# A change to a kernel

A Trainium2 kernel in raw Bass. Each change is traced through the code before it is run; then its result is given, and at the end why.

## The inputs

From the reference program:

~~~python
D_MODEL = 1024
BATCH = 1
SEQ = 1024
DEPTH = 1
CHUNK = 64
HEAD_DIM = 64
PLE_DIM = 256
EPS = 1e-6
A_HEADS = 8
A_KV_HEADS = 2
A_GROUP = A_HEADS // A_KV_HEADS
A_WINDOW = 128
A_BAND_CHUNKS = A_WINDOW // CHUNK
A_WIDTH = A_HEADS * HEAD_DIM
A_QKV = (A_HEADS + 2 * A_KV_HEADS) * HEAD_DIM
B_HEADS = 16
B_HEAD_DIM = 64
B_WIDTH = B_HEADS * B_HEAD_DIM
B_GROUPS = 2
B_STATE = 128
B_CONV = 4
B_XBC = B_WIDTH + 2 * B_GROUPS * B_STATE
B_IN = B_WIDTH + B_XBC + B_HEADS
C_HEADS = 8
C_WIDTH = C_HEADS * HEAD_DIM
C_LEFT_CHUNKS = 8
C_BAND_CHUNKS = C_LEFT_CHUNKS + 1
C_REL_FUTURE = CHUNK - 1
C_REL_PAST = 256
C_REL_SIZE = C_REL_FUTURE + C_REL_PAST + 1
C_QKV = 3 * C_WIDTH
MIX_WIDTH = A_WIDTH + B_WIDTH + C_WIDTH
IN_WIDTH = A_QKV + B_IN + C_QKV
PEER_HEADS = 8
PEER_KEYS = 128
PEER_EXPERTS = PEER_KEYS * PEER_KEYS
PEER_KEY_DIM = 256
PEER_TOPK = 16
PEER_TOKEN_BLOCK = 128
kernel_name = "hybrid_stream_swa_ssd_chunkrel_peer"
~~~

The reference program's inputs, by name, type and shape:

~~~text
x: float32 [1, 1024, 1024]
p: float32 [1, 1, 1024, 256]
mix_norm: float32 [1, 1024]
w_in: float32 [1, 1024, 4880]
a_q_norm: float32 [1, 64]
a_k_norm: float32 [1, 64]
a_sinks: float32 [1, 8]
a_out_norm: float32 [1, 512]
b_conv_w: float32 [1, 4, 1536]
b_conv_b: float32 [1, 1536]
b_dt_bias: float32 [1, 16]
b_a_log: float32 [1, 16]
b_d: float32 [1, 16]
b_out_norm: float32 [1, 1024]
c_q_norm: float32 [1, 64]
c_k_norm: float32 [1, 64]
c_rel_bias: float32 [1, 8, 320]
c_out_norm: float32 [1, 512]
w_out: float32 [1, 2048, 1024]
ffn_norm: float32 [1, 1024]
peer_w_query: float32 [1, 1024, 2048]
peer_sub_keys: float32 [1, 8, 2, 128, 128]
peer_u: float32 [1, 16384, 1024]
peer_v: float32 [1, 16384, 1024]
ple_norm: float32 [1, 1024]
ple_w_gate: float32 [1, 1024, 1024]
ple_w_proj: float32 [1, 256, 1024]
~~~

## The kernel

This version passes the check below. Parts that the changes do not touch are left out, as marked.

~~~python
from contextlib import ExitStack
import numpy as np
import concourse.bass as bass
from concourse import mybir
F32 = mybir.dt.float32
U32 = mybir.dt.uint32
ALU = mybir.AluOpType
ACT = mybir.ActivationFunctionType
AX = mybir.AxisListType
P = 128
SEQ, D = 1024, 1024
TILES = SEQ // P
DCH = D // P
CHUNK, HD = 64, 64
# ... lines 15 to 19 left out
B_WIDTH, B_HEADS, B_GROUPS, B_CONV = 1024, 16, 2, 4
B_HALF = B_WIDTH // B_GROUPS
# ... lines 22 to 30 left out
PH, PK, PKD, TOPK = 8, 128, 256, 16
KK = PH * TOPK
GT = 2
GROUPS = TILES // GT
NG = GT * P
RW, UNIT, WCH = 3, 512, 4
RU, RV, Q = 8, 8, 4
# ... lines 38 to 43 left out
PART = 2 * TOPK
SEG_PARTS = 4
# ... lines 46 to 63 left out
    at = [((i + 0.5) / len(steps), n, i) for n, steps in enumerate(lists) for i in range(len(steps))]
# ... lines 65 to 75 left out
    for n, (_, t) in enumerate(c_items(g, half)):
# ... lines 77 to 150 left out
    turned = [[("y_t", "b", t, half) for half in range(2)] for t in tiles_of(g)]
    mixed = [("y_t", which, t, 0) for which in "ac" for t in tiles_of(g)]
# ... lines 153 to 166 left out
PACE = dict(n1=9.0, n1_t=1.2, p=7.5, p_sum=2.0, root=4.0, a_k=0.7, a_turn=1.2, c_turn=1.2, a_s=4.2, a_t=1.0, a_v=0.7, a_o=4.0, c_s=3.0,
            c_u=1.0, c_v=0.8, c_o=3.5, x=1.5, x_conv=5.4, dt=1.8, dt_soft=2.5, cs=0.4, z=7.5, y_n=8.0, b_seg=1.4, b_turn=5.0, b_cb=1.6,
            b_off=14.7, b_diag=3.0, b_state=2.6, z_gate=4.5, y_t=1.4, b_n=10.0, o=7.5, n2=14.0, n2_t=1.2, q_t=1.2, q_s=1.2)
# ... lines 170 to 218 left out
    for g, (begin, end) in zip(range(1, GROUPS), FRONT_SPANS):
        steps = front_steps(g) + query_steps(g, range(QUERY_UNITS))
        cost = np.cumsum([PACE.get(st[0], 0.2) for st in steps])
        n, first, last = begin, slot_time(begin), slot_time(end)
# ... lines 223 to 248 left out
class Bank:
    def __init__(self, place, before, waits, begin, done):
        self.place, self.n, self.waits, self.begin, self.done = place, before, waits, begin, done
class BankPlan:
    def __init__(self):
        self.filled, self.copied, self.banks, self.used = {}, {}, {}, {}
        self.last, self.held, self.turn = {}, {}, 0
    def take(self, key, pool, width, copies, counted=True, hold=False):
# ... lines 257 to 261 left out
        begin = self.copied.get(name, 0)
        self.banks[key] = Bank(name, self.filled.get(name, 0), waits, begin, begin + copies)
        self.filled[name] = self.filled.get(name, 0) + counted
        self.copied[name] = begin + copies
# ... lines 266 to 305 left out
        elif kind in ("a_s", "c_s"):
# ... lines 307 to 319 left out
        elif kind in ("g_mm", "g_ple") and at[1] == 0:
            plan.take((kind, at[0]), pool, 2, 1, hold=(kind == "g_ple" and at[0] == LAST))
        elif kind in singles:
# ... lines 323 to 331 left out
class Trunk:
    def __init__(self, nc, ctx, io):
# ... lines 334 to 337 left out
        self.bank = plan.banks
# ... lines 339 to 343 left out
        self.ps = ctx.enter_context(nc.psum_tensor("ps", [P, 8, 512], F32))
# ... lines 345 to 354 left out
        self.mix_gain, self.out_gain, self.ple_gain, self.qk_gain, self.sink, rows, taps, self.conv_bias, wdt = self.const_parts()
        self.rows = rows.rearrange("p (j h) -> p j h", h=B_HEADS)
        self.taps = taps.rearrange("p (c j) -> p c j", j=B_CONV)
        self.wdt = wdt.rearrange("p (c n) -> p c n", n=B_HEADS)
# ... lines 359 to 373 left out
        self.from_start = sb("from_start", [P, HB])
# ... lines 375 to 403 left out
        self.xend = cut(7168, 1024)
# ... lines 405 to 416 left out
        self.y_b = arena(2048, 2048).rearrange("p (t n) -> p t n", n=B_WIDTH)
# ... lines 418 to 466 left out
        self.after = dram("after", (SEQ, D))
        self.cs_rows = dram("cs_rows", (GT * B_HEADS, P))
# ... lines 469 to 483 left out
        self.filled = {p: sem(f"filled_{p}") for p in used}
        self.copied = {p: sem(f"copied_{p}") for p in used}
# ... lines 486 to 515 left out
        at, parts = 0, []
# ... lines 517 to 551 left out
def sync_program(nc, sp, k, io):
    x = io["x"][0]
    rows = lambda ap, t: ap[t * P:(t + 1) * P, :]
    pitch = C_NEAR + P
    every = k.c_bias_all.rearrange("q (h m) -> q h m", h=C_HEADS)
    def filled(key):
        b = k.bank[key]
        sp.wait_ge(k.filled[b.place], b.n + 1)
    def copied(key):
        b = k.bank[key]
        sp.wait_ge(k.copied[b.place], b.done)
# ... lines 563 to 572 left out
    def load_x(t):
        sp.dma_start(k.x_in[:, t % 2, :], rows(x, t)).then_inc(k.x_here[t % 2], 16)
    def load_c_bias(g, i):
        sp.dma_start(k.c_bias[:, i % 2, C_FAR:], k.c_bias_all[:, i * C_NEAR:(i + 1) * C_NEAR]).then_inc(k.bias_in[i % 2], 16)
    def begin():
# ... lines 578 to 598 left out
    def before_out(g):
        copied(("y_t", "b", g * GT + GT - 1, 1))
        for lt in range(GT):
            sp.dma_start(k.h_of(g * GT + lt), rows(x, g * GT + lt)).then_inc(k.h_in[lt], 16)
# ... lines 603 to 605 left out
    def keep_tiles(g):
        for t in filter(through_hbm, tiles_of(g)):
            sp.wait_ge(k.un_full, t + 1)
            sp.dma_start(rows(k.stream, t), k.h_of(t)).then_inc(k.h_out, 16)
# ... lines 610 to 614 left out
    def seg_rows(t):
        sp.wait_ge(k.cs_out, 16)
        src = k.cs_rows[t * B_HEADS:(t + 1) * B_HEADS, :].rearrange("h l -> (h l)").partition_broadcast(P)
        sp.dma_start(k.seg_early[t].rearrange("p b n -> p (b n)"), src).then_inc(k.seg1_in if t else k.seg0_in, 16)
    def stream_in(t):
# ... lines 620 to 624 left out
        sp.dma_start(k.tile_io[:, t % 2, :], rows(k.stream, t)).then_inc(k.tile_here, 16)
# ... lines 626 to 630 left out
    def gate_tile(t):
        if t:
            filled(("g_p", t - 1))
        sp.dma_start(k.p_tok, rows(io["p"][0, 0], t)).then_inc(k.p_in, 16)
        if t < LAST - KEPT:
# ... lines 636 to 638 left out
            sp.dma_start(k.hg[:, t % 2, :], rows(k.after, t)).then_inc(k.hg_in[t % 2], 16)
    def store(t):
        if t < LAST:
            sp.wait_ge(k.g_done, t + 1)
            sp.dma_start(rows(k.out, t), k.sum_of(t)).then_inc(k.stored, 16)
            return
        for half in range(2):
            sp.wait_ge(k.g_done, t + 1 + half)
            sp.dma_start(rows(k.out, t)[:, half_of(half)], k.hg[:, t % 2, half_of(half)]).then_inc(k.stored, 16)
    begin()
    for step in whole_program(LATER["SP"]):
# ... lines 650 to 673 left out
        elif kind == "y_t" and at[0] == "b" and at[1] % GT == GT - 1 and at[2]:
# ... lines 675 to 679 left out
        elif kind == "add" and at[0] < LAST - KEPT:
            sp.wait_ge(k.sum_full, at[0] + 1)
            sp.dma_start(rows(k.after, at[0]), k.tile_io[:, at[0] % 2, :]).then_inc(k.after_out, 16)
# ... lines 683 to 692 left out
def gpsimd_program(nc, pool, k, io):
# ... lines 694 to 716 left out
    def gather_u(n):
# ... lines 718 to 726 left out
        row, here, _ = k.u_slot(n)
        nc.gpsimd.indirect_dma_start(row, None, io["peer_u"][0],
                                     bass.IndirectOffsetOnAxis(ap=k.idx_u[:, t % 2, j:j + 1], axis=0)).then_inc(here, 16)
    def gather_v(n):
        m, r = divmod(n, PART)
        column = r % Q * (PART // Q) + r // Q
        if r == 0:
            b = k.bank["rows", m]
# ... lines 735 to 739 left out
        row, here, _ = k.v_slot(n)
# ... lines 741 to 748 left out
def scalar_program(nc, act, k):
    chain = Chain(act, k.act_link)
    act_fn = nc.scalar.activation
    def filled(key):
        b = k.bank[key]
        act.wait_ge(k.filled[b.place], b.n + 1)
        return b, k.place[b.place], k.copied[b.place]
    def copied(key):
        b = k.bank[key]
        act.wait_ge(k.copied[b.place], b.done)
    def root(mean, width):
        return act_fn(mean, mean, ACT.Sqrt, bias=k.eps[:, 0:1], scale=1.0 / width)
    def n1(g):
# ... lines 762 to 764 left out
        if g == 0:
            chain.link(act_fn(k.ms[:, 0:1], k.eps[:], ACT.Sqrt, bias=k.eps[:, 0:1], scale=1.0))
# ... lines 767 to 771 left out
        for lt in range(GT):
            act.wait_ge(k.n1_rs, GT * g + lt + 1)
            act_fn(k.xn[:, lt, :], k.x_in[:, lt, :], ACT.Copy, scale=k.ms[:, lt:lt + 1]).then_inc(k.xn_full, 1)
    def a_bias(g):
# ... lines 776 to 781 left out
        for i in range(A_HEADS):
            slope = float(np.float32(2.0 ** (-8.0 * (i + 1) / A_HEADS)))
            act_fn(k.a_bias[:, i, :], k.dist[:], ACT.Copy, scale=slope).then_inc(k.a_bias_full, 1)
# ... lines 785 to 789 left out
    def project(g, unit, half):
        if half == 0:
            return
        for lt, t in enumerate(tiles_of(g)):
            _, ps, copied_ = filled(("p", g, unit, lt))
            if unit == "akv":
                squares(g, unit, lt, ps[:, 0:P], P, copied_)
                act_fn(k.kn_a[:, lt, :], ps[:, 0:P], ACT.Copy).then_inc(copied_, 1)
                act_fn(k.v_a[:, t % 3, :], ps[:, P:2 * P], ACT.Copy).then_inc(copied_, 1)
            elif unit == "aq":
                squares(g, unit, lt, ps, UNIT, copied_)
                act_fn(k.qn_a[:, lt].rearrange("p a s d -> p s a d"), ps.rearrange("p (s a d) -> p s a d", s=2, d=HD),
                       ACT.Copy).then_inc(copied_, 1)
            elif unit == "cv":
                act_fn(k.v_c[:, t % 6, :], ps, ACT.Copy).then_inc(copied_, 1)
            elif unit in ("ck", "cq"):
                squares(g, unit, lt, ps, UNIT, copied_)
                act_fn(k.cn[:, "kq".index(unit[1]), lt, :], ps, ACT.Copy).then_inc(copied_, 1)
            else:
                act_fn(k.q[:, lt, :], ps, ACT.Copy).then_inc(copied_, 1)
    def head_roots(g, kind):
        last = k.sq_no[g, "aq" if kind == "a" else kind, GT - 1]
        act.wait_ge(k.sq_sum, last + 1)
        at, n = dict(a=(0, 20), ck=(20, 16), cq=(36, 16))[kind]
        root(k.hm[:, at:at + n], HD).then_inc(k.rooted, 1)
    def gains():
        act.wait_ge(k.qk_ready, 2)
    def a_k(g):
        if g == 0:
            gains()
        _, ps, copied_ = filled(("a_k", g))
        for lt, t in enumerate(tiles_of(g)):
            act_fn(k.kT_a[:, t % 3, :], ps[:, lt * P:(lt + 1) * P], ACT.Copy, scale=k.qk_gain[:, 1:2]).then_inc(copied_, 1)
    def a_turn(t):
        _, ps, copied_ = filled(("a_turn", t))
        lt = t % GT
        act_fn(k.qT_a[:, :, lt * P:(lt + 1) * P], ps.rearrange("p (a n) -> p a n", n=P), ACT.Copy, scale=k.qk_gain[:, 0:1]).then_inc(copied_, 1)
    def c_turn(t, kind):
        _, ps, copied_ = filled(("c_turn", t, kind))
        lt = t % GT
        dst, gain = ((k.kT_c[:, :, t % 6, :], k.qk_gain[:, 3:4]) if kind == "ck" else
                     (k.qT_c[:, :, lt * P:(lt + 1) * P], k.qk_gain[:, 2:3]))
        act_fn(dst, ps.rearrange("p (a n) -> p a n", n=P), ACT.Copy, scale=gain).then_inc(copied_, 1)
    def a_s(t, p):
# ... lines 834 to 836 left out
        for side in range(2):
            i = p + 4 * side
            part = k.a_logits[:, o % 2, side, 0:n]
            act_fn(part, part, ACT.Exp, bias=k.a_neg[:, lt, i:i + 1], scale=-1.0, accum_out=k.a_sum[:, lt, i:i + 1]).then_inc(k.a_p_full, 1)
    def copy_turned(key, no, n):
        _, ps, copied_ = filled(key)
        act_fn((k.pT_a if key[0] == "a_t" else k.pT_c)[:, no % 2, 0:n, :], ps[:, 0:n * P].rearrange("p (k n) -> p k n", n=P), ACT.Copy).then_inc(copied_, 1)
    def a_o(t):
        act.wait_ge(k.se_full, t + 1)
        part = k.a_sink[:, t % GT, :]
        act_fn(part, part, ACT.Exp, scale=-1.0).then_inc(k.se_exp, 1)
    def c_s(g, half, n):
# ... lines 849 to 852 left out
        act_fn(part, part, ACT.Exp, bias=k.c_neg[:, lt, i:i + 1], scale=-1.0, accum_out=k.c_sum[:, lt, i:i + 1]).then_inc(k.c_p_full, 1)
    def x_copy(g, c):
        _, ps, copied_ = filled(("x", g, c))
# ... lines 856 to 862 left out
        act_fn(raw[:, 0:B_CONV - 1], k.hist[:, c, :], ACT.Copy).then_inc(k.raw_full, 1)
        act_fn(raw[:, B_CONV - 1:], ps[:, 0:NG], ACT.Copy).then_inc(copied_, 1)
        act_fn(k.xbc[:, c, :], ps[:, 0:NG], ACT.Identity, scale=k.taps[:, c, B_CONV - 1:B_CONV],
               bias=k.conv_bias[:, c:c + 1]).then_inc(copied_, 1)
        act.wait_ge(k.raw_full, o + 1)
        act_fn(k.hist[:, c, :], ps[:, NG - B_CONV + 1:NG], ACT.Copy).then_inc(copied_, 1)
# ... lines 869 to 871 left out
    def dt_soft(g):
        if g == 0:
            act.wait_ge(k.consts_in, 16)
            act_fn(k.rows[:, 1, :], k.rows[:, 1, :], ACT.Exp).then_inc(k.rows_ready, 1)
        act.wait_ge(k.dt_soft, g + 1)
        chain.link(act_fn(k.soft[:, 1, :], k.soft[:, 1, :], ACT.Exp, scale=-1.0))
        act_fn(k.soft[:, 1, :], k.soft[:, 1, :], ACT.Ln, bias=1.0).then_inc(k.dt_exp, 1)
    def cs(g):
        b, ps, copied_ = filled(("cs", g))
        n = GT * B_HEADS
        act_fn(k.cs[:], ps[:, 0:n], ACT.Copy).then_inc(copied_, 1)
        if g == 0:
            act_fn(k.csT[:], ps[0:n, P:2 * P], ACT.Copy).then_inc(copied_, 1)
        act_fn(k.from_start[:], ps[:, 0:n], ACT.Exp).then_inc(copied_, 1)
# ... lines 886 to 888 left out
    def z(t, u):
        _, ps, copied_ = filled(("z", t, u))
        act_fn(k.z_of(t // GT)[:, t % GT, u * UNIT:(u + 1) * UNIT], ps, ACT.Copy).then_inc(copied_, 1)
    def y_n(g):
# ... lines 893 to 901 left out
        for i, part in enumerate(parts):
            act_fn(part, part, ACT.Copy, scale=k.ms[:, 2 + i:3 + i]).then_inc(k.yn_full, 1)
    def b_seg_part(t, i):
        g, lt = divmod(t, GT)
        b, ps, copied_ = filled(("b_seg", t, i))
        if i == 0 and lt == 0:
            act.wait_ge(k.pv_done, k.pv_no["c_v", g, 1, len(c_units(g, 1)) - 1] + 1)
        elif i == 0:
            filled(("b_diag", t - 1, 1))
        heads = B_HEADS // SEG_PARTS
        for j in range(heads):
            hd = i * heads + j
            at = lt * B_HEADS + hd
            last = act_fn(k.seg[:, hd, :], ps[:, j * P:(j + 1) * P], ACT.Relu, bias=k.cs[:, at:at + 1], scale=-1.0)
        last.then_inc(copied_, 1)
        if i == SEG_PARTS - 1:
            act.wait_ge(copied_, b.done)
            act_fn(k.seg, k.seg, ACT.Exp, scale=-1.0).then_inc(k.seg_exp, 1)
    def b_seg(t):
        act.wait_ge(k.seg1_in if t else k.seg0_in, 16)
        lt, seg = t % GT, k.seg_of(t)
        for hd in range(B_HEADS):
            at = lt * B_HEADS + hd
            last = act_fn(seg[:, hd, :], seg[:, hd, :], ACT.Relu, bias=k.cs[:, at:at + 1], scale=-1.0)
# ... lines 926 to 931 stand in the diff
    def z_silu(g):
        for t in tiles_of(g):
            for u in range(2):
                copied(("z", t, u))
        act_fn(k.z_of(g), k.z_of(g), ACT.Silu).then_inc(k.z_full, 1)
    def b_n(t, n):
        act.wait_ge(k.gated, t + n)
        if t >= GT:
            act.wait_ge(k.bn_full, t)
        at = 6 + t % GT
        for i in range(n):
            lt = t % GT + i
            chain.link(act_fn(k.z_of(t // GT)[:, lt, :], k.y_b[:, lt, :], ACT.Square, accum_out=k.ms[:, at + i:at + i + 1]))
        root(k.ms[:, at:at + n], B_WIDTH).then_inc(k.bn_root, 1)
        act.wait_ge(k.bn_rs, norm_no(t) + 1)
        for i in range(n):
            y = k.y_b[:, t % GT + i, :]
            act_fn(y, y, ACT.Copy, scale=k.ms[:, at + i:at + i + 1]).then_inc(k.bn_full, 1)
    def n2(t, n):
        g = t // GT
        for lt in range(t % GT, t % GT + n):
            copied(("o", g, 1, lt))
        for i in range(t, t + n):
            chain.link(act_fn(k.un[:, i % GT, :], k.h_of(i), ACT.Square, accum_out=k.rs[:, i:i + 1]))
        root(k.rs[:, t:t + n], D).then_inc(k.n2_root, 1)
    def hold(t):
        copied(("o", t // GT, 1, 0))
        act.wait_ge(k.after_out, 16 * (t - 1))
        act_fn(k.tile_io[:, t % 2, :], k.h_of(t), ACT.Copy).then_inc(k.tile_held, 1)
    def n2_t(t, half):
        _, ps, copied_ = filled(("n2_t", t, half))
        lt = t % GT
        act_fn(k.uT[:, 4 * half:4 * half + 4, lt * P:(lt + 1) * P], ps.rearrange("p (c n) -> p c n", n=P), ACT.Copy).then_inc(copied_, 1)
    def q_t(t, u):
        _, ps, copied_ = filled(("q_t", t, u))
        act_fn(k.qT[:, t % GT, :], ps, ACT.Copy).then_inc(copied_, 1)
    def q_s(t, u):
        _, ps, copied_ = filled(("q_s", t, u))
        if t >= 2:
            act.wait_ge(k.scores_taken, (t - 2) * PH + 2 * u + 2)
        act_fn(k.scores[:, t % 2, 2 * u:2 * u + 2, :], ps.rearrange("p (h n) -> p h n", h=2), ACT.Copy).then_inc(copied_, 1)
    def g_exp(kk):
# ... lines 974 to 976 left out
        chain.link(act_fn(k.negbest[:], k.best[:, 0:1], ACT.Copy, scale=-1.0))
        act_fn(k.gexp[:], k.best[:], ACT.Exp, bias=k.negbest[:, 0:1], accum_out=k.gsum[:, 0:1]).then_inc(k.gexp_full, 1)
    def turn_f(kk, part):
        if part == 0:
# ... lines 981 to 983 left out
            act_fn(k.top_f[:], k.top_i[:], ACT.Copy).then_inc(k.top_f_full, 1)
        elif part == 1:
            act.wait_ge(k.pair_full, kk + 1)
            act_fn(k.pair_f[:], k.pair_i[:].rearrange("p a b -> p (a b)"), ACT.Copy).then_inc(k.pair_f_full, 1)
        else:
            par, at = kk // PH % 2, kk % PH * TOPK
            act.wait_ge(k.rows_full, kk + 1)
            if kk >= 2 * PH:
                _, here, count = k.u_slot((kk - 2 * PH + 1) * TOPK - 1)
                act.wait_ge(here, count)
            act_fn(k.idx_u[:, par, at:at + TOPK], k.row_f[:, par, at:at + TOPK], ACT.Copy).then_inc(k.idx_full, 1)
    def g_gate(kk):
        act.wait_ge(k.gsum_full, kk + 1)
        at = kk % PH * TOPK
        if kk >= 2 * PH:
            act.wait_ge(k.weights_full, (kk - 2 * PH) // 2 + 1)
        act_fn(k.gates[:, kk // PH % 2, at:at + TOPK], k.gexp[:], ACT.Copy, scale=k.gsum[:, 0:1]).then_inc(k.gates_full, 1)
# ... lines 1001 to 1004 left out
    def w_turn(m):
        _, ps, copied_ = filled(("w_turn", m))
        act_fn(k.wT[:], ps[:, 0:PART], ACT.Copy).then_inc(copied_, 1)
    def rows_of_values(m):
        _, ps, copied_ = filled(("rows", m))
        if m >= 2:
            _, here, count = k.v_slot((m - 1) * PART - 1)
            act.wait_ge(here, count)
        act_fn(k.idx_v[:, m % 2, :], ps[:, 0:PART], ACT.Copy).then_inc(copied_, 1)
    def copy_scaled(key, dst, gains):
        _, ps, copied_ = filled(key)
        for c in range(4):
            act_fn(dst[:, c, :], ps[:, c * P:(c + 1) * P], ACT.Copy, scale=gains[:, c:c + 1]).then_inc(copied_, 1)
    def n1_t(t, half):
        four = slice(4 * half, 4 * half + 4)
        copy_scaled(("n1_t", t, half), k.uT[:, four, t % GT * P:(t % GT + 1) * P], k.mix_gain[:, four])
    def y_t(which, t, half):
        at = dict(a=0, b=4 + 4 * half, c=12)[which]
        copy_scaled(("y_t", which, t, half), k.yT[:, at:at + 4, t % GT * P:(t % GT + 1) * P], k.out_gain[:, at:at + 4])
    def g_t(t, half):
        four = slice(4 * half, 4 * half + 4)
        copy_scaled(("g_t", t, half), k.fT[:, four, :], k.ple_gain[:, four])
    spread = k.spread[:, 32:].rearrange("k (b c q m) -> k b c q m", b=2, c=EDGE, q=Q)
    def spread_weights(b):
# ... lines 1029 to 1033 left out
        for s in range(Q):
            own = slice(s * PART, (s + 1) * PART)
            src = k.wT[own, :].rearrange("k (q c) -> k c q", q=Q)[:, b % 2 * EDGE:(b % 2 + 1) * EDGE, :]
            act_fn(spread[own, b % 2, :, :, s], src, ACT.Copy).then_inc(k.spread_full, 1)
# ... lines 1038 to 1046 left out
        chain.link(act_fn(k.g_square, k.sum_of(t), ACT.Square, accum_out=k.g_ms[:, 0:1]))
        root(k.g_ms[:, 0:1], D).then_inc(k.g_root, 1)
    def g_p(t):
        _, ps, copied_ = filled(("g_p", t))
        act_fn(k.p_T, ps[:, 0:PLE].rearrange("p (c n) -> p c n", n=P), ACT.Copy).then_inc(copied_, 1)
    def g_sig(t):
        b, ps, copied_ = filled(("g_mm", t))
# ... lines 1054 to 1056 left out
        if t < LAST:
            act_fn(k.gate, ps, ACT.Sigmoid, scale=k.g_ms[:, 0:1]).then_inc(copied_, 1)
            return
        for half in range(2):
            act.wait_ge(k.filled[b.place], b.n + 1 + half)
            act_fn(k.gate[:, half_of(half)], ps[:, half_of(half)], ACT.Sigmoid, scale=k.g_ms[:, 0:1]).then_inc(copied_, 1)
    act.wait_ge(k.consts_made, 6)
    for step in whole_program(LATER["ACT"]):
# ... lines 1065 to 1075 left out
            a_turn(*at)
        elif kind == "c_turn":
            c_turn(*at)
        elif kind == "a_s":
            a_s(*at)
        elif kind == "a_t":
            copy_turned(step, k.pv_no["a_v", at[0], at[1]], 2 * min(at[0] + 1, 2))
        elif kind == "a_o":
            a_o(*at)
        elif kind == "c_s":
            c_s(*at)
        elif kind == "c_u":
            copy_turned(step, k.pv_no["c_v", at[0], at[1], at[2]], len(c_units(at[0], at[1])[at[2]]))
        elif kind == "x":
            x_copy(*at)
        elif kind == "x_silu":
            x_silu(*at)
        elif kind == "dt_soft":
            dt_soft(*at)
        elif kind == "cs":
            cs(*at)
        elif kind == "z":
            z(*at)
        elif kind == "y_n":
# ... lines 1100 to 1105 stand in the diff
            z_silu(*at)
        elif kind == "b_n":
            b_n(*at)
        elif kind == "n2":
            n2(*at)
        elif kind == "n2_t":
            n2_t(*at)
        elif kind == "hold":
            hold(*at)
        elif kind == "q_t":
            q_t(*at)
        elif kind == "q_s":
            q_s(*at)
        elif kind == "g_exp":
            g_exp(*at)
        elif kind == "turn_f":
            turn_f(*at)
        elif kind == "g_gate":
            g_gate(*at)
        elif kind == "gelu":
            gelu(*at)
        elif kind == "n1_t" and by_scalar("n1_t", at[0]):
            n1_t(*at)
        elif kind == "y_t" and by_scalar("y_t", at[1]):
            y_t(*at)
        elif kind == "g_t" and by_scalar("g_t", at[0]):
            g_t(*at)
        elif kind == "rows":
# ... lines 1134 to 1144 left out
def vector_program(nc, dve, k):
    chain = Chain(dve, k.dve_link)
    tt, ts, stt = nc.vector.tensor_tensor, nc.vector.tensor_scalar, nc.vector.scalar_tensor_tensor
    heads = lambda ap, d=HD: ap.rearrange("p (h d) -> p h d", d=d)
    spread_heads = lambda ap, n: ap.unsqueeze(2).broadcast_to([P, n, HD])
    by_tile = lambda ap: ap.rearrange("p (t h) -> p t h", h=B_HEADS)
    row_of = lambda j: k.rows[:, j:j + 1, :].broadcast_to([P, GT, B_HEADS])
    def filled(key):
        b = k.bank[key]
        dve.wait_ge(k.filled[b.place], b.n + 1)
        return b, k.place[b.place], k.copied[b.place]
    def copied(key):
        b = k.bank[key]
        dve.wait_ge(k.copied[b.place], b.done)
    def make_c_bias():
# ... lines 1160 to 1162 left out
        chain.link(ts(k.ext[:, 0:far], k.head_row[:, REL_SIZE - 1:REL_SIZE].broadcast_to([C_HEADS, far]), 1.0, None, ALU.mult))
        rest = C_NEAR + P - far - REL_SIZE
        chain.link(ts(k.ext[:, far + REL_SIZE:], k.head_row[:, 0:1].broadcast_to([C_HEADS, rest]), 1.0, None, ALU.mult))
        ts(k.ext, k.ext, k.head_row[:, REL_SIZE - 1:REL_SIZE], -1.0, ALU.subtract, ALU.mult).then_inc(k.ext_made, 1)
    def make_a_bias():
        dve.wait_ge(k.a_dist, 1)
        other = k.cand.rearrange("p a b -> p (a b)")
        chain.link(ts(other, k.dist[:], -1.0, None, ALU.mult))
        chain.link(tt(k.dist[:], k.dist[:], other, ALU.max))
# ... lines 1172 to 1175 left out
    def scale_gains():
        dve.wait_ge(k.consts_in, 16)
        for j in (0, 2):
            ts(k.qk_gain[:, j:j + 1], k.qk_gain[:, j:j + 1], -HD ** -0.5, None, ALU.mult).then_inc(k.qk_ready, 1)
        ts(k.sink, k.sink, -1.0, None, ALU.mult).then_inc(k.sink_turned, 1)
# ... lines 1181 to 1183 left out
    def n1_t(t, half):
        if t == 0 and half == 0:
            dve.wait_ge(k.consts_in, 16)
        _, ps, copied_ = filled(("n1_t", t, half))
        lt = t % GT
        tt(k.uT[:, 4 * half:4 * half + 4, lt * P:(lt + 1) * P], ps.rearrange("p (c n) -> p c n", n=P),
           k.mix_gain[:, 4 * half:4 * half + 4].unsqueeze(2).broadcast_to([P, 4, P]), ALU.mult).then_inc(copied_, 1)
    def square_sums(g, unit):
        for lt in range(GT):
            b = k.bank["p", g, unit, lt]
            at, n = dict(akv=(lt * 10 + 8, 2), aq=(lt * 10, 8), ck=(20 + lt * 8, 8), cq=(36 + lt * 8, 8))[unit]
            dve.wait_ge(k.copied[b.place], b.begin + 1)
            o = k.sq_no[g, unit, lt]
            nc.vector.tensor_reduce(k.hm[:, at:at + n], heads(k.sq[:, o % 2, 0:n * HD]), axis=AX.X, op=ALU.add).then_inc(k.sq_sum, 1)
    def head_roots(g, kind):
        dve.wait_ge(k.rooted, k.root_no["root", g, kind] + 1)
        at, n = dict(a=(0, 20), ck=(20, 16), cq=(36, 16))[kind]
        chain.link(nc.vector.reciprocal(k.hm[:, at:at + n], k.hm[:, at:at + n]))
        for lt in range(GT):
            if kind == "a":
                for unit in ("akv", "aq"):
                    copied(("p", g, unit, lt))
                part = k.kn_a[:, lt, :].rearrange("p (h d) -> p h d", d=HD)
                tt(part, part, spread_heads(k.hm[:, lt * 10 + 8:lt * 10 + 10], 2), ALU.mult).then_inc(k.hn_full, 1)
                part = k.qn_a[:, lt].rearrange("p a s d -> p s a d")
                scale = k.hm[:, lt * 10:lt * 10 + 8].rearrange("p (s a) -> p s a", s=2).unsqueeze(3).broadcast_to([P, 2, 4, HD])
                tt(part, part, scale, ALU.mult).then_inc(k.hn_full, 1)
            else:
                copied(("p", g, kind, lt))
                part = heads(k.cn[:, "kq".index(kind[1]), lt, :])
                tt(part, part, spread_heads(k.hm[:, at + lt * 8:at + lt * 8 + 8], 8), ALU.mult).then_inc(k.hn_full, 1)
    def a_s(t, p):
        _, ps, copied_ = filled(("a_s", t, p))
# ... lines 1217 to 1223 left out
        for side in range(2):
            i = p + 4 * side
            nc.vector.tensor_tensor_reduce(
                out=k.a_logits[:, o % 2, side, 0:n], in0=ps[:, side * 512:side * 512 + n], in1=k.a_bias[:, i, 2 * P - n:],
                scale=1.0, scalar=k.sink[:, i:i + 1], op0=ALU.add, op1=ALU.min, accum_out=k.a_neg[:, lt, i:i + 1]).then_inc(copied_, 1)
    def a_o(t):
# ... lines 1230 to 1232 left out
        tt(k.a_sink[:, lt, :], k.sink[:], k.a_neg[:, lt, :], ALU.subtract).then_inc(k.se_full, 1)
# ... lines 1234 to 1236 left out
        chain.link(tt(total, total, k.a_sink[:, lt, :], ALU.add))
# ... lines 1238 to 1240 left out
        tt(heads(k.y_a[:, lt, :]), heads(k.place[b.place]), spread_heads(total, A_HEADS), ALU.mult).then_inc(k.copied[b.place], 1)
# ... lines 1242 to 1246 left out
    def c_s(g, half, no):
        _, ps, copied_ = filled(("c_s", g, half, no))
# ... lines 1249 to 1253 left out
        nc.vector.tensor_tensor_reduce(
            out=k.c_logits[:, o % 2, 0:n], in0=ps[:, 0:n], in1=k.c_bias[:, i % 2, C_KEYS - n:], scale=1.0, scalar=-NEG,
            op0=ALU.add, op1=ALU.min, accum_out=k.c_neg[:, lt, i:i + 1]).then_inc(copied_, 1)
    def c_o(g, half):
# ... lines 1258 to 1262 left out
        for lt in range(GT):
            ins = tt(heads(k.y_c[:, lt, half * 256:(half + 1) * 256]), heads(k.place[b.place][:, lt * 256:(lt + 1) * 256]),
                     spread_heads(k.c_sum[:, lt, half * 4:half * 4 + 4], 4), ALU.mult)
            ins.then_inc(k.copied[b.place], 1)
    def x_conv(g, c):
# ... lines 1268 to 1270 left out
        for j in range(B_CONV - 1):
            ins = stt(a, k.raw[:, c % 2, j:j + NG], k.taps[:, c, j:j + 1], a, ALU.mult, ALU.add)
# ... lines 1273 to 1275 left out
    def dt(g):
        _, ps, copied_ = filled(("dt", g))
        if g == 0:
            dve.wait_ge(k.consts_in, 16)
        tt(by_tile(k.soft[:, 0, :]), by_tile(ps[:, 0:GT * B_HEADS]), row_of(0), ALU.add).then_inc(copied_, 1)
    def dt_soft(g):
        copied(("dt", g))
        chain.link(ts(k.soft[:, 2, :], k.soft[:, 0, :], 0.0, None, ALU.max))
        stt(k.soft[:, 1, :], k.soft[:, 2, :], 2.0, k.soft[:, 0, :], ALU.mult, ALU.subtract).then_inc(k.dt_soft, 1)
        dve.wait_ge(k.dt_exp, g + 1)
        tt(k.dt[:], k.soft[:, 1, :], k.soft[:, 2, :], ALU.add).then_inc(k.dt_done, 1)
        dve.wait_ge(k.dt_done, g + 1)
        if g == 0:
            dve.wait_ge(k.rows_ready, 1)
        if g >= 2:
            filled(("b_seg", g * GT - 1, SEG_PARTS - 1))
        stt(by_tile(k.dtA[:]), by_tile(k.dt[:]), -1.0, row_of(1), ALU.mult, ALU.mult).then_inc(k.dtA_full, 1)
    def cs(g):
        b, ps, copied_ = filled(("cs", g))
        n = GT * B_HEADS
        dve.wait_ge(copied_, b.begin + (3 if g else 4))
        tt(k.to_end[:], ps[:, 2 * P:2 * P + n], k.cs[:], ALU.subtract).then_inc(copied_, 1)
    def of_heads(table, t, c):
        at = t % GT * B_HEADS + c * 8
        return spread_heads(table[:, at:at + 8], 8)
    def b_turn(t, c):
# ... lines 1302 to 1308 stand in the diff
        tt(heads(k.cbm, P), heads(ps[:, 2 * P:4 * P], P), k.tri[:].unsqueeze(1).broadcast_to([P, B_GROUPS, P]), ALU.mult).then_inc(copied_, 1)
    def b_off(t, c):
        g, o = t // GT, t * B_GROUPS + c
        b, ps, copied_ = filled(("b_off", t, c))
# ... lines 1313 to 1319 stand in the diff
            copied(("b_cb", t))
        part = k.seg_of(t)[:, c * 8:c * 8 + 8, :]
        tt(part, part, k.cbm[:, c * P:(c + 1) * P].unsqueeze(1).broadcast_to([P, 8, P]), ALU.mult).then_inc(k.m_full, 1)
        dve.wait_ge(copied_, b.done)
        copied(("b_turn", t, c))
        y = k.y_b[:, t % GT, cols]
        tt(y, y, k.xend[:, cols], ALU.add).then_inc(k.off_added, 1)
        dve.wait_ge(k.off_added, o + 1)
        tt(heads(k.xend[:, cols]), heads(k.xdt[:, cols]), of_heads(k.to_end, t, c), ALU.mult).then_inc(k.xend_full, 1)
    def b_diag(t, c):
        _, ps, copied_ = filled(("b_diag", t, c))
        y = k.y_b[:, t % GT, c * B_HALF:(c + 1) * B_HALF]
        tt(y, ps, y, ALU.add).then_inc(copied_, 1)
    def b_state(t, c):
        _, ps, copied_ = filled(("b_state", t, c))
        dve.wait_ge(k.state_full, t * B_GROUPS + c + 1)
        part = k.state[:, c * B_HALF:(c + 1) * B_HALF]
        tt(part, ps, part, ALU.add).then_inc(copied_, 1)
    def z_gate(t):
        dve.wait_ge(k.z_full, t // GT + 1)
        for c in range(B_GROUPS):
            copied(("b_diag", t, c))
        y = k.y_b[:, t % GT, :]
        tt(y, y, k.z_of(t // GT)[:, t % GT, :], ALU.mult).then_inc(k.gated, 1)
    def y_t(which, t, half):
        _, ps, copied_ = filled(("y_t", which, t, half))
        lt = t % GT
        at = dict(a=0, b=4 + 4 * half, c=12)[which]
        tt(k.yT[:, at:at + 4, lt * P:(lt + 1) * P], ps.rearrange("p (c n) -> p c n", n=P),
           k.out_gain[:, at:at + 4].unsqueeze(2).broadcast_to([P, 4, P]), ALU.mult).then_inc(copied_, 1)
    def o_half(g, c, lt):
        _, ps, copied_ = filled(("o", g, c, lt))
        dve.wait_ge(k.h_in[lt], 16 * (g + 1))
        h = k.h_of(g * GT + lt)[:, c * UNIT:(c + 1) * UNIT]
        tt(h, ps, h, ALU.add).then_inc(copied_, 1)
# ... lines 1355 to 1358 left out
    def n2(t, n):
# ... lines 1360 to 1366 left out
        for lt in range(t % GT, t % GT + n):
            stt(k.un[:, lt, :], k.h_of(g * GT + lt), k.rs[:, g * GT + lt:g * GT + lt + 1], k.gain_row[:], ALU.mult, ALU.mult).then_inc(k.un_full, 1)
# ... lines 1369 to 1374 left out
    def top(kk, step):
# ... lines 1376 to 1387 left out
        elif step == 2:
            dve.wait_ge(k.scores_taken, kk + 1)
            chain.link(tt(k.cand, k.top[:, 0, :].unsqueeze(2).broadcast_to([P, TOPK, TOPK]),
# ... lines 1391 to 1401 left out
        elif step == 4:
# ... lines 1403 to 1405 left out
            chain.link(tt(k.hot[:], k.pair_f[:].unsqueeze(2).broadcast_to([P, 2 * TOPK, TOPK]),
# ... lines 1407 to 1409 left out
            chain.link(tt(by_side, by_side, k.top_f[:].unsqueeze(2).broadcast_to([P, 2, TOPK, TOPK]), ALU.mult))
            chain.link(nc.vector.tensor_reduce(k.halves[:], by_side, axis=AX.X, op=ALU.add))
        else:
            par, at = kk // PH % 2, kk % PH * TOPK
            if kk >= 2 * PH:
                b = k.bank["rows", (kk - 2 * PH) // 2]
                dve.wait_ge(k.filled[b.place], b.n + 1)
                dve.wait_ge(k.idx_full, kk - 2 * PH + 1)
            stt(k.row_f[:, par, at:at + TOPK], k.halves[:, 0, :], float(PK), k.halves[:, 1, :], ALU.mult, ALU.add).then_inc(k.rows_full, 1)
# ... lines 1419 to 1421 left out
    def keep_un(t):
# ... lines 1423 to 1431 left out
        stt(k.un_ps, k.tile_io[:, t % 2, :], k.rs[:, t:t + 1], k.gain_row[:], ALU.mult, ALU.mult).then_inc(k.un_kept, 1)
    def dot(n):
# ... lines 1434 to 1438 left out
        nc.vector.tensor_tensor_reduce(out=row, in0=row, in1=k.un_ps, scale=1.0, scalar=0.0, op0=ALU.mult, op1=ALU.add,
                                       accum_out=k.dots[:, t % 2, j:j + 1]).then_inc(k.u_free, 1)
    def weigh(m):
# ... lines 1442 to 1446 left out
        t, part = m // PARTS, slice(m % PARTS * PART, (m % PARTS + 1) * PART)
        tt(k.weights[:, part], k.dots[:, t % 2, part], k.gates[:, t % 2, part], ALU.mult).then_inc(k.weights_full, 1)
    def add_values(t):
# ... lines 1450 to 1456 left out
        if t < LAST:
            place = k.sum_of(t) if t >= LAST - KEPT else k.tile_io[:, t % 2, :]
            tt(place, k.acc_ps, k.tile_io[:, t % 2, :], ALU.add).then_inc(k.sum_full, 1)
            return
        dve.wait_ge(k.stored, 16 * LAST)
        for half in range(2):
            cols = half_of(half)
            tt(k.hg[:, LAST % 2, cols], k.acc_ps[:, cols], k.tile_io[:, LAST % 2, cols], ALU.add).then_inc(k.sum_full, 1)
    def g_t(t, half):
        _, ps, copied_ = filled(("g_t", t, half))
        tt(k.fT[:, half * 4:half * 4 + 4, :], ps.rearrange("p (c n) -> p c n", n=P),
           k.ple_gain[:, half * 4:half * 4 + 4].unsqueeze(2).broadcast_to([P, 4, P]), ALU.mult).then_inc(copied_, 1)
    def g_out(t):
        b, ps, copied_ = filled(("g_ple", t))
        if t == LAST:
            mixed = k.bank["g_mm", t]
            for half in range(2):
                cols = half_of(half)
                dve.wait_ge(k.copied[mixed.place], mixed.begin + 1 + half)
                tt(k.gate[:, cols], ps[:, cols], k.gate[:, cols], ALU.mult).then_inc(copied_, 1)
                dve.wait_ge(copied_, b.begin + 1 + half)
                tt(k.hg[:, t % 2, cols], k.hg[:, t % 2, cols], k.gate[:, cols], ALU.add).then_inc(k.g_done, 1)
            return
        copied(("g_mm", t))
        tt(k.gate, ps, k.gate, ALU.mult).then_inc(copied_, 1)
        dve.wait_ge(copied_, b.done)
        tt(k.sum_of(t), k.sum_of(t), k.gate, ALU.add).then_inc(k.g_done, 1)
    for step in whole_program(LATER["DVE"]):
# ... lines 1485 to 1520 left out
        elif kind == "b_turn":
            b_turn(*at)
        elif kind == "b_cb":
            b_cb(*at)
        elif kind == "b_off":
            b_off(*at)
# ... lines 1527 to 1535 left out
        elif kind == "y_t" and not by_scalar("y_t", at[1]):
            y_t(*at)
# ... lines 1538 to 1559 left out
def tensor_program(nc, pe, k):
# ... lines 1561 to 1571 left out
    def copied(key):
        b = k.bank[key]
        pe.wait_ge(k.copied[b.place], b.done)
# ... lines 1575 to 1578 left out
    def cols(t):
        return slice(t % GT * P, (t % GT + 1) * P)
    def n1_t(t, half):
        pe.wait_ge(k.xn_full, t + 1)
        ps, filled = open_(("n1_t", t, half))
# ... lines 1584 to 1587 left out
    def project(g, unit, half):
        if unit == "akv":
# ... lines 1590 to 1593 left out
            for lt, t in enumerate(tiles_of(g)):
                ps, filled = open_(("p", g, unit, lt))
                for c in range(DCH):
                    last = mm(ps[:, 0:2 * P], k.uT[:, c, cols(t)], w[:, c, :], start=(c == 0), stop=(c == DCH - 1))
# ... lines 1598 to 1607 left out
        for lt, t in enumerate(tiles_of(g)):
            ps, filled = again(("p", g, unit, lt)) if half else open_(("p", g, unit, lt))
            for c in range(WCH):
                last = mm(ps, k.uT[:, half * WCH + c, cols(t)], w[:, c, :], start=(half == 0 and c == 0), stop=(half == 1 and c == WCH - 1))
# ... lines 1612 to 1617 left out
        ps, filled = open_(("a_k", g))
# ... lines 1619 to 1624 left out
        ps, filled = open_(("a_turn", t))
# ... lines 1626 to 1630 left out
        ps, filled = open_(("c_turn", t, kind))
# ... lines 1632 to 1637 left out
    def a_s(t, p):
        copied(("a_turn", t))
        copied(("a_k", t // GT))
        ps, filled = open_(("a_s", t, p))
        for n, kt in enumerate(a_keys(t)):
            for side in range(2):
                half = slice(side * HD, (side + 1) * HD)
                at = side * 512 + n * P
                last = mm(ps[:, at:at + P], k.qT_a[half, p, cols(t)], k.kT_a[half, kt % 3, :], start=True, stop=True)
# ... lines 1647 to 1650 left out
        ps, filled = open_(("a_t", t, p))
# ... lines 1652 to 1657 left out
    def a_v(t, p):
        copied(("a_t", t, p))
        ps, _ = open_(("a_out", t)) if p == 0 else again(("a_out", t))
        no, n = k.pv_no["a_v", t, p], len(a_keys(t))
        for side in range(2):
            i = p + 4 * side
            for j, kt in enumerate(a_keys(t)):
                last = mm(ps[:, i * HD:(i + 1) * HD], k.pT_a[:, no % 2, side * n + j, :], k.v_a[:, kt % 3, side * HD:(side + 1) * HD],
                          start=(j == 0), stop=(j == n - 1))
        last.then_inc(k.pv_done, 1)
    def y_t(which, t, half):
        g = t // GT
        if which == "b":
            pe.wait_ge(k.bn_full, t + 1)
            src = k.y_b[:, t % GT, half * 512:(half + 1) * 512]
# ... lines 1673 to 1675 left out
        ps, filled = open_(("y_t", which, t, half))
# ... lines 1677 to 1679 left out
    def c_s(g, half, no):
# ... lines 1681 to 1683 left out
        ps, filled = open_(("c_s", g, half, no))
        side = slice(i % 2 * HD, (i % 2 + 1) * HD)
        for n, kt in enumerate(c_keys(t)):
            last = mm(ps[:, n * P:(n + 1) * P], k.qT_c[side, i // 2, cols(t)], k.kT_c[side, i // 2, kt % 6, :], start=True, stop=True)
# ... lines 1688 to 1692 left out
        ps, filled = open_(("c_u", g, half, u))
# ... lines 1694 to 1697 left out
    def c_v(g, half, u):
# ... lines 1699 to 1703 left out
        ps, _ = again(("c_out", g, half)) if u else open_(("c_out", g, half))
        no = k.pv_no["c_v", g, half, u]
        for j, (n, kt) in enumerate(parts):
            i, t = items[n]
            at = t % GT * 256 + i % 4 * HD
            last = mm(ps[:, at:at + HD], k.pT_c[:, no % 2, j, :], k.v_c[:, kt % 6, i * HD:(i + 1) * HD],
# ... lines 1710 to 1713 left out
        ps, filled = open_(("x", g, c))
# ... lines 1715 to 1717 left out
    def dt(g):
        if g == 0:
            pe.wait_ge(k.consts_in, 16)
        ps, filled = open_(("dt", g))
        for lt in range(GT):
            for c in range(DCH):
                last = mm(ps[:, lt * B_HEADS:(lt + 1) * B_HEADS], k.uT[:, c, lt * P:(lt + 1) * P], k.wdt[:, c, :],
                          start=(c == 0), stop=(c == DCH - 1))
        last.then_inc(filled, 1)
    def cs(g):
        pe.wait_ge(k.dtA_full, g + 1)
        ps, filled = open_(("cs", g))
        n = GT * B_HEADS
# ... lines 1731 to 1734 left out
    def b_seg(t, i):
        ps, filled = open_(("b_seg", t, i))
        heads = B_HEADS // SEG_PARTS
        for j in range(heads):
            at = t % GT * B_HEADS + i * heads + j
            last = mm(ps[:, j * P:(j + 1) * P], k.dtA[:, at:at + 1].broadcast_to([P, P]), k.tri[:], start=True, stop=True)
        last.then_inc(filled, 1)
    def b_turn(t, c):
        pe.wait_ge(k.silu_full, t // GT + 1)
        ps, filled = open_(("b_turn", t, c))
        for j in range(4):
            last = turn(ps[:, j * P:(j + 1) * P], k.xbc[:, 4 * c + j, cols(t)], ident)
        last.then_inc(filled, 1)
    def b_cb(t):
        ps, filled = open_(("b_cb", t))
        for c in range(B_GROUPS):
            turn(ps[:, c * P:(c + 1) * P], k.xbc[:, 8 + c, cols(t)], ident)
        for c in range(B_GROUPS):
            last = mm(ps[:, (2 + c) * P:(3 + c) * P], k.xbc[:, 8 + c, cols(t)], k.xbc[:, 8 + B_GROUPS + c, cols(t)], start=True, stop=True)
        last.then_inc(filled, 1)
    def half_of_b(c):
        return slice(c * B_HALF, (c + 1) * B_HALF)
    def b_off(t, c):
        if t:
            copied(("b_state", t - 1, c))
        else:
            pe.wait_ge(k.zeroed, 3)
        ps, filled = open_(("b_off", t, c))
        mm(ps, k.xbc[:, 8 + B_GROUPS + c, cols(t)], k.state[:, half_of_b(c)], start=True, stop=True).then_inc(filled, 1)
    def b_diag(t, c):
        pe.wait_ge(k.m_full, t * B_GROUPS + c + 1)
        ps, filled = open_(("b_diag", t, c))
        for j in range(8):
            hd = c * 8 + j
            last = mm(ps[:, j * HD:(j + 1) * HD], k.seg_of(t)[:, hd, :], k.xdt[:, hd * HD:(hd + 1) * HD], start=True, stop=True)
        last.then_inc(filled, 1)
    def b_state(t, c):
        pe.wait_ge(k.xend_full, t * B_GROUPS + c + 1)
        copied(("b_cb", t))
        ps, filled = open_(("b_state", t, c))
        mm(ps, k.bnat[:, c * P:(c + 1) * P], k.xend[:, half_of_b(c)], start=True, stop=True).then_inc(filled, 1)
    def z(t, u):
        w = [block(t // GT, U_Z + 2 * u + half) for half in range(2)]
        ps, filled = open_(("z", t, u))
        for c in range(DCH):
            last = mm(ps, k.uT[:, c, cols(t)], w[c // WCH][:, c % WCH, :], start=(c == 0), stop=(c == DCH - 1))
        last.then_inc(filled, 1)
    def o(g, c, part):
        w = block(g, U_O + o_order(g).index((c, part)))
        if c == 0:
            for t in tiles_of(g):
                copied(("y_t", *(("a", t, 0), ("c", t, 0), ("b", t, 0), ("b", t, 1))[part]))
        for lt, t in enumerate(tiles_of(g)):
            ps, filled = again(("o", g, c, lt)) if part else open_(("o", g, c, lt))
            for j in range(WCH):
                last = mm(ps, k.yT[:, k.o_chunks[part] + j, cols(t)], w[:, j, :], start=(part == 0 and j == 0), stop=(part == 3 and j == WCH - 1))
# ... lines 1791 to 1796 left out
        ps, filled = open_(("n2_t", t, half))
# ... lines 1798 to 1803 left out
        ps, filled = open_(("q_t", t, u))
# ... lines 1805 to 1810 left out
        ps, filled = open_(("q_s", t, u))
# ... lines 1812 to 1819 left out
    def rows_of_values(m):
        pe.wait_ge(k.rows_full, 2 * (m + 1))
        ps, filled = open_(("rows", m))
# ... lines 1823 to 1825 left out
        ps, filled = open_(("w_turn", m))
        turn_part(ps, k.weights[:, m % PARTS * PART:(m % PARTS + 1) * PART]).then_inc(filled, 1)
    def values(t, c):
# ... lines 1829 to 1836 left out
        for j in range(Q):
            _, here, count = k.v_slot(t * P + c * Q + j)
            pe.wait_ge(here, count)
        for half in range(2):
            for j in range(Q):
                row, _, _ = k.v_slot(t * P + c * Q + j)
# ... lines 1843 to 1848 left out
        ps, filled = open_(("g_p", t))
# ... lines 1850 to 1859 left out
        ps, filled = open_(("g_t", t, half))
# ... lines 1861 to 1869 left out
        ps, filled = again(("g_mm", t))
# ... lines 1871 to 1881 left out
        ps, filled = again(("g_ple", t))
# ... lines 1883 to 1958 left out
def build(nc, io, out):
    with ExitStack() as ctx:
# ... lines 1961 to 1964 left out
        def _(sp):
            sync_program(nc, sp, k, io)
        @block.gpsimd
        def _(pool):
            gpsimd_program(nc, pool, k, io)
        @block.scalar
        def _(act):
            scalar_program(nc, act, k)
        @block.vector
        def _(dve):
            vector_program(nc, dve, k)
        @block.tensor
        def _(pe):
            tensor_program(nc, pe, k)
_INS = ["x", "p", "c_rel_bias", "ffn_norm", "peer_u", "peer_v", "ple_w_gate", "ple_w_proj"]
def weight_blocks(w_in, w_out, w_query):
    rows = WCH * P
# ... lines 1982 to 1985 left out
    for at in [0, c0 + C_WIDTH, c0, c0 + 2 * C_WIDTH]:
# ... lines 1987 to 2018 left out
~~~

## The check

Each version is built for the chip and then run in the instruction-level simulator with its race detector on. The run must end, and the outputs must be finite and agree with the reference within bounds. A version can fail by a data race, a semaphore race, a deadlock, NaN or inf, wrong values, a read of memory that it has not written, or a refusal by the build. The simulator fills memory that was never written with NaN and refuses most reads of bytes that still belong to an earlier tile. The race detector takes semaphore waits and drains, with what follows from them, as order. Queue order serves between TensorE's matmuls and transposes, except in the row-tile case below; on another engine it does not order a compute instruction's write after an earlier compute instruction's read, whatever the distance. It also counts as data races, when nothing orders them, two engines on one PSUM bank and 32-partition quadrant, reads included; two matmuls from different row tiles of one tiling mode into one bank and quadrant; and two Pool instructions in which different Q7 cores both read or both write the same 16 partitions, the cores being counted from each operand's start partition. A wait on an engine's compute instruction covers its earlier compute instructions. Most reads of SBUF or PSUM bytes last written under another tensor's name are refused, padding included.

## Change 1, to the kernel above

~~~diff
--- before.py
+++ after.py
@@ -926,6 +926,17 @@
         last.then_inc(k.seg_rel, 1)
         act.wait_ge(k.seg_rel, t + 1)
         act_fn(seg, seg, ACT.Exp, scale=-1.0).then_inc(k.seg_exp, 1)
+    def scale_heads(dst, ps, table, at):
+        for j in range(8):
+            cols = slice(j * HD, (j + 1) * HD)
+            last = act_fn(dst[:, cols], ps[:, cols], ACT.Copy, scale=table[:, at + j:at + j + 1])
+        return last
+    def b_turn(t, c):
+        _, ps, copied_ = filled(("b_turn", t, c))
+        scale_heads(k.y_b[:, t % GT, c * B_HALF:(c + 1) * B_HALF], ps, k.rows[:, 2, :], c * 8).then_inc(copied_, 1)
+    def b_off(t, c):
+        _, ps, copied_ = filled(("b_off", t, c))
+        scale_heads(k.xend[:, c * B_HALF:(c + 1) * B_HALF], ps, k.from_start, t % GT * B_HEADS + c * 8).then_inc(copied_, 1)
     def b_cb(t):
         _, ps, copied_ = filled(("b_cb", t))
         act_fn(k.bnat, ps[:, 0:2 * P], ACT.Copy).then_inc(copied_, 1)
@@ -1100,6 +1111,10 @@
             y_n(*at)
         elif kind == "b_seg":
             (b_seg if at[0] < GT else b_seg_part)(*at)
+        elif kind == "b_turn" and at[0] >= GT:
+            b_turn(*at)
+        elif kind == "b_off" and at[0] >= GT:
+            b_off(*at)
         elif kind == "b_cb":
             b_cb(*at)
         elif kind == "z_silu":
@@ -1302,7 +1317,8 @@
         _, ps, copied_ = filled(("b_turn", t, c))
         cols = slice(c * B_HALF, (c + 1) * B_HALF)
         tt(heads(k.xdt[:, cols]), heads(ps), of_heads(k.dt, t, c), ALU.mult).then_inc(copied_, 1)
-        tt(heads(k.y_b[:, t % GT, cols]), heads(ps), spread_heads(k.rows[:, 2, c * 8:c * 8 + 8], 8), ALU.mult).then_inc(copied_, 1)
+        if t < GT:
+            tt(heads(k.y_b[:, t % GT, cols]), heads(ps), spread_heads(k.rows[:, 2, c * 8:c * 8 + 8], 8), ALU.mult).then_inc(copied_, 1)
     def b_cb(t):
         b, ps, copied_ = filled(("b_cb", t))
         dve.wait_ge(copied_, b.begin + 1)
@@ -1313,7 +1329,8 @@
         if c == 0:
             dve.wait_ge(k.tables_full, g + 1)
         cols = slice(c * B_HALF, (c + 1) * B_HALF)
-        tt(heads(k.xend[:, cols]), heads(ps), of_heads(k.from_start, t, c), ALU.mult).then_inc(copied_, 1)
+        if t < GT:
+            tt(heads(k.xend[:, cols]), heads(ps), of_heads(k.from_start, t, c), ALU.mult).then_inc(copied_, 1)
         tt(heads(k.state[:, cols]), heads(k.state[:, cols]), of_heads(k.whole, t, c), ALU.mult).then_inc(k.state_full, 1)
         if c == 0:
             dve.wait_ge(k.seg_exp, t + 1)
~~~

### Trace

1. The hunks in the diff's order.
   - Hunk 1 adds to `scalar_program` the helpers `scale_heads`, `b_turn` and `b_off`. They touch the PSUM banks of keys `("b_turn", t, c)` and `("b_off", t, c)`, plus `k.y_b`, `k.xend`, `k.rows[:, 2, :]`, `k.from_start`, and the `filled`/`copied` semaphores of those banks.
   - Hunk 2 adds dispatch on ScalarE for both kinds when `at[0] >= GT`, so t = 2 to 7.
   - Hunk 3 restricts the VectorE write of `k.y_b` in `b_turn` to t < 2. The `k.xdt` product stays for every t.
   - Hunk 4 restricts the VectorE write of `k.xend` from `ps` in `b_off` to t < 2. The state product stays.

2. `scale_heads` shapes. `cols` runs from 0:64 (j=0) through 256:320 (j=4) to 448:512 (j=7), eight pieces covering 512 columns. This matches `B_HALF` = 1024 // 2 = 512. For c=1, `table[:, at + j]` with `at = 8` reads columns 8 to 15 of `rows[:, 2, :]`, which has 16. For `from_start`, `at = t % 2 * 16 + c * 8` peaks at 24, and 24 + 7 = 31 stays inside the 32 columns that `cs` writes (`n = GT * B_HEADS`). ScalarE may read PSUM, and a [P, 1] scale is a pointer operand that it takes. Legal and in bounds. The arithmetic equals the removed VectorE products head by head.

3. Counts on the `b_off` bank. For t=2, c=0, ScalarE's last of eight instructions raises `copied_` once; VectorE's only increment there is now under `if t < GT:`. One increment replaces one. VectorE later does `dve.wait_ge(copied_, b.done)` before `tt(y, y, k.xend[:, cols], ALU.add)`. A wait on an engine's compute instruction covers its earlier compute instructions, so all eight `xend` pieces are covered.

4. Is the `b_off` bank read by two engines? For t >= 2 the VectorE body waits for `filled`, then uses only `k.state`, `k.whole`, `k.seg`, `k.cbm`, `k.y_b`, `k.xend`, `k.xdt` and `k.to_end`. No `ps` operand remains outside `if t < GT:`. Only ScalarE reads that bank after TensorE fills it. Closed for this bank.

5. Could ScalarE overwrite `xend` while it is in use? For t=2, c=0, TensorE's `b_off` first does `copied(("b_state", t - 1, c))`, that is b_state(1,0). VectorE raises that after `b_state(1,0)` filled, which followed the matmul reading `k.xend[:, half_of_b(c)]`. ScalarE waits on the later fill of `b_off(2,0)`, so TensorE's read is behind it, and VectorE's earlier write behind `xend_full`. The chain closes the suspicion.

6. `from_start` is written and then read on ScalarE. For t=2, `cs(1)` writes it with an Exp. `b_seg_part(2, 3)` does `act.wait_ge(copied_, b.done)` on its own increments, which would cover that Exp if that step stands before `b_off(2,0)` in the ScalarE order. The order generator is left out, so this access stays undecided. The write for the next group after the ScalarE read also depends on order that is not fully printed.

7. Counts on the `b_turn` bank. For t=2, c=0, VectorE raises `copied_` once after the `xdt` product and ScalarE raises it once after the eighth piece. Before the change VectorE raised it twice. The total stays 2, and `copied(("b_turn", t, c))` in VectorE's `b_off` waits for both, so the `y_b` addition follows ScalarE's writes. The two increments may come in either order, but a wait for the full total needs both. No count fault.

8. Can the two readers of the `b_turn` bank overlap? TensorE's four `turn` calls for t=2, c=0 end in `last.then_inc(filled, 1)`. On VectorE: `_, ps, copied_ = filled(("b_turn", t, c))`, then `tt(heads(k.xdt[:, cols]), heads(ps), of_heads(k.dt, t, c), ALU.mult)`. On ScalarE: `_, ps, copied_ = filled(("b_turn", t, c))`, then at once `scale_heads(k.y_b[...], ps, ...)`. Each `filled` helper waits only on `k.filled[b.place]` reaching `b.n + 1`, TensorE's increment. Both engines are therefore released by the same event.

9. Is there an indirect order between those reads? For VectorE first, ScalarE would need a wait on VectorE's `copied_` increment; between its `filled` and its first `act_fn` no such wait stands. For ScalarE first, VectorE would need a wait at `b.begin + 1`; the printed body goes from `filled` to `cols` to `tt` without one. Waits from earlier steps cannot help, because both reads come after this bank's fill and neither has been signalled then. The contrast is `b_cb`, where VectorE has `dve.wait_ge(copied_, b.begin + 1)`, and `cs`, where it has `dve.wait_ge(copied_, b.begin + (3 if g else 4))`. Each holds VectorE until ScalarE is through with the bank.

10. Do the accesses touch one bank and one quadrant? `heads(ps)` and the eight 64-column pieces cover the same 512 fp32 columns, one 2 KiB bank, on all 128 partitions. The PSUM page of the Trainium skill counts a ScalarE read against a VectorE read on one bank and quadrant as a collision, and requires a semaphore guard by bank and quadrant. Both accesses being reads does not excuse them. The same pair recurs for c=1 and for the middle trip t=4, and last at t=7, c=1.

11. Remaining place: `y_b`. ScalarE's write for t=2 reuses slot 0, which TensorE read for `("y_t", "b", 0, half)`. Whether ScalarE has seen that read finish depends on the left-out order and `by_scalar`, so it is only a possible second race. Deadlock: ScalarE's new waits need only TensorE fills, whose printed prerequisites in `b_turn` are `silu_full` and the bank's earlier copies. No cycle shows.

12. Ranking. The unordered ScalarE and VectorE reads of the `b_turn` bank, first at t=2, c=0, are certain in the sense of missing order on every schedule. The `y_b` reuse and the `from_start` accesses are only possible. Values and counts look right. The forecast is a data race reported as a PSUM bank conflict.

Verdict before the run: it fails with a data race (chance of passing: 4 in 100).

### Result

The version failed with a data race.

~~~text
PsumBankConflict: PSUM bank conflict (core 0): DVE READ(ps) and the earlier Activation READ(ps) both use PSUM bank 3, partitions 0-31, and nothing orders them: the earlier instruction is Activation instruction #569 and engine DVE is only synchronized with Activation instructions through #549.
Prior Instruction I-9839 : ACT Activation out=[dt.float32@front_set+20928:[[26118, 128], [1, 64]]] in=[dt.float32@ps_set+1984:[[4096, 128], [1, 64]], 0, dt.float32@consts_set+83:[[280, 128], [1, 1]], 0] func=ActivationFunctionType.Copy  update:S[copied_b3]++1
Current Instruction I-14293 : DVE TensorTensor wait:S[filled_b3]>=42 out=[dt.float32@front_set+6144:[[26118, 128], [1, 512]]] in=[dt.float32@ps_set+1536:[[4096, 128], [1, 512]], dt.float32@dt_set:[[32, 128], [1, 8], [0, 64]]] op=AluOpType.mult  update:S[copied_b3]++1
~~~

## Trying a fix

Steps 8 to 10 found this fault: PSUM bank 3 is `("b_turn", t, c)`. Activation #569 reads at `ps_set+1984`, 1536 + 448, the piece j=7; the DVE `xdt` product waits only for `filled_b3` at 42, and DVE knows Activation through #549. VectorE must wait for ScalarE's increment, as `b_cb` does.

~~~diff
--- before.py
+++ after.py
@@ -1315,5 +1315,7 @@
         return spread_heads(table[:, at:at + 8], 8)
     def b_turn(t, c):
-        _, ps, copied_ = filled(("b_turn", t, c))
+        b, ps, copied_ = filled(("b_turn", t, c))
+        if t >= GT:
+            dve.wait_ge(copied_, b.begin + 1)
         cols = slice(c * B_HALF, (c + 1) * B_HALF)
         tt(heads(k.xdt[:, cols]), heads(ps), of_heads(k.dt, t, c), ALU.mult).then_inc(copied_, 1)
~~~

From t=2 on, VectorE waits for `b.begin + 1`, which only ScalarE's eighth piece can supply, so all eight reads precede the `xdt` product. VectorE's own increment follows the wait and the total stays 2. The new risk is a deadlock if ScalarE's left-out order puts a step that needs later VectorE work before its `b_turn`. Hidden races on `y_b` or `from_start` also remain possible, though TensorE's fills and the `b_seg_part` wait likely cover them. Chance of passing: 77 in 100.

The patched version passed the check.

The pass confirms that the wait at `b.begin + 1` orders the two reads and that no deadlock follows; the patched version was not run on a chip. It cures the fault. All of the change stays; the `xdt` product now stands behind ScalarE's eight pieces. "VectorE must wait for ScalarE's increment" is too strong: an order the other way would also part the reads. The forecast's "likely cover" rested on left-out order. No other place to mend shows.

## Why change 1 failed

The rule is the check's: accesses by two engines to one PSUM bank and 32-partition quadrant need an order, reads included. A wait that both engines make on TensorE's fill puts each behind the fill and neither behind the other. Before the change both reads stood on VectorE, so one engine alone emptied the bank.

A chip would be harmed when the reads overlap: the PSUM page of the Trainium skill reports, as measured, that a ScalarE read against a VectorE read raises `PSUM_COLLISION`, status 1004, with wrong data. The failing version was not run on a chip.

The trace in hindsight. The forecast of the trace was right. Steps 8 to 10 decided it, and they hold. Step 7's total of 2 on the bank agrees with the patch, whose wait at `b.begin + 1` takes the first increment and leaves the second to VectorE.

Steps 6 and 11 rested on left-out order and said so. The pass reports no race on `from_start` or `y_b` in the patched version. The patch adds no wait to ScalarE's program, so the first write of `y_b` in ScalarE's `b_turn`, at t=2, c=0, has the same waits before it as in the failing version; the pass therefore speaks against a second race there. Which left-out lines give that order is not shown.

To carry over. When one of two accesses to a PSUM bank and quadrant moves to another engine, check that the two are ordered with each other, directly or through other waits. A shared wait on the fill and an unchanged total of increments do not do that.
